# A change to a kernel

A Trainium2 kernel in Tile. Each change is traced through the code before it is run; then its result is given, and at the end why.

## The inputs

From the reference program:

~~~python
D_MODEL = 1024
BATCH = 1
SEQ = 1024
DEPTH = 1
CHUNK = 64
N_ATTN_HEADS = 8
HEAD_DIM = 64
ATTN_WIDTH = N_ATTN_HEADS * HEAD_DIM
CONV_GROUPS = 8
CONV_WIDTH_CH = 512
CONV_K = 3
Q_BLOCK = 128
FFN_HIDDEN = int(math.ceil(8 * D_MODEL / 3 / 256) * 256)
RMS_EPS = 1e-6
_COLS = [ATTN_WIDTH, ATTN_WIDTH, ATTN_WIDTH, N_ATTN_HEADS,
         CONV_WIDTH_CH, CONV_WIDTH_CH, CONV_WIDTH_CH,
         D_MODEL, D_MODEL]
IN_COLS = sum(_COLS)
_SPLITS = list(np.cumsum(_COLS)[:-1])
kernel_name = "hybrid_shortconv_fox_sandwich_block"
_drawn_inputs = setup_inputs
def setup_inputs(seed: int = 0) -> dict:
    key = jax.random.key(seed)
    ks = jax.random.split(key, 12)
    f32 = jnp.float32
    def nrm(k, shape, fan_in):
        return jax.random.normal(k, shape, f32) * (fan_in ** -0.5)
    def gain(k):
        return 1.0 + 0.05 * jax.random.normal(k, (DEPTH, D_MODEL), f32)
    return {
        "x": jax.random.normal(ks[0], (BATCH, SEQ, D_MODEL), f32),
        "norm_mix_pre": gain(ks[1]),
        "norm_mix_post": gain(ks[2]),
        "w_in": nrm(ks[3], (DEPTH, D_MODEL, IN_COLS), D_MODEL),
        "b_f": 2.0 + 0.5 * jax.random.normal(ks[4], (DEPTH, N_ATTN_HEADS), f32),
        "conv_w": nrm(ks[5], (DEPTH, CONV_K, CONV_WIDTH_CH), CONV_K),
        "w_branch": nrm(ks[6], (DEPTH, 2, ATTN_WIDTH, D_MODEL), ATTN_WIDTH),
        "w_out": nrm(ks[7], (DEPTH, D_MODEL, D_MODEL), D_MODEL),
        "norm_ffn_pre": gain(ks[8]),
        "norm_ffn_post": gain(ks[9]),
        "w_gate_up": nrm(ks[10], (DEPTH, D_MODEL, 2 * FFN_HIDDEN), D_MODEL),
        "w_down": nrm(ks[11], (DEPTH, FFN_HIDDEN, D_MODEL), FFN_HIDDEN),
    }
def setup_inputs(seed=0):
    import zlib
    import numpy as np
    out = dict(_drawn_inputs(seed))
    spreads = {}
    factors = {}
    for name, (base, spread) in spreads.items():
        noise = np.random.default_rng([zlib.crc32(name.encode()), seed]).standard_normal(out[name].shape)
        drawn = base * np.exp(spread * noise) if base else spread * noise
        out[name] = __import__('jax').numpy.asarray(drawn.astype(out[name].dtype))
    for name, factor in factors.items():
        out[name] = (out[name] * factor).astype(out[name].dtype)
    return out
~~~

## The kernel

This version passes the check below. Parts that the changes do not touch are left out, as marked.

~~~python
from collections import defaultdict, deque
from contextlib import ExitStack
from types import SimpleNamespace
import concourse.bass as bass
import concourse.tile as tile
from concourse import mybir
from concourse.masks import make_identity, make_upper_triangular
from concourse._compat import with_exitstack
F32 = mybir.dt.float32
F32R = mybir.dt.float32r
AF = mybir.ActivationFunctionType
ALU = mybir.AluOpType
PSUM = bass.MemoryType.PSUM
DRAM = bass.MemoryType.DRAM
P = 128
S = 1024
D = 1024
KT = D // P
ST = S // P
NC = 512
H = 8
HD = 64
AW = 512
FH = 2816
NF = FH // P
NK = NF // 2
NG = (NK + 1) // 2
EPS = 1e-6
BIG = 1e30
C_Q, C_K, C_V = 0, 512, 1024
C_GB, C_GC, C_HC = 1544, 2056, 2568
C_GATE_C, C_GATE_A = 3080, 4104
VF = AW + H
HV = VF // 2
TAIL = 4
NPRE = 11
# ... lines 37 to 54 left out
):
# ... lines 56 to 59 left out
        def __init__(self, name):
            self.name, self.engine = name, getattr(bass_nc, name)
        def __getattr__(self, name):
            def call(*args, **kw):
                ins = getattr(self.engine, name)(*args, **kw)
                if self.name in strict[0] and ins is not None:
                    tc.keep_in_program_order(ins)
                return ins
            return call
# ... lines 69 to 78 left out
    def pool(name, bufs=1, side="left", space=None):
        kw = dict(name=name, bufs=bufs)
        if space is not DRAM:
            kw["reuse_waits"] = "tile"
        if space is not None:
            kw["space"] = space
        else:
            kw["side"] = side
        stack = ExitStack()
        ctx.callback(stack.close)
        return stack.enter_context(tc.tile_pool(**kw)), stack.close
    def f32(ap):
        return ap.bitcast(F32)
    def add(o, a, b):
        nc.vector.tensor_tensor(o, a, b, op=ALU.add)
    def sub(o, a, b):
        nc.vector.tensor_tensor(o, a, b, op=ALU.subtract)
    def mul(o, a, b):
        nc.vector.tensor_tensor(o, a, b, op=ALU.mult)
    def pinned(call, *names):
        was, strict[0] = strict[0], names
        call()
        strict[0] = was
    def ahead(call, by=80):
        with tc.high_priority(offset=by):
            call()
    def copy(o, a):
        nc.scalar.activation(o, a, AF.Copy)
    def split(hi, lo, src):
        copy(hi, src)
        sub(lo, src, f32(hi))
    def mm3(ps, a, b, start, stop, **kw):
        ah, al = a
        bh, bl = b
        nc.tensor.matmul(ps, ah, bh, start=start, stop=False, **kw)
        nc.tensor.matmul(ps, ah, bl, start=False, stop=False, **kw)
        nc.tensor.matmul(ps, al, bh, start=False, stop=stop, **kw)
    cpool, _ = pool("const")
    stat, _ = pool("stat", 4, side="right")
    stat.tile([P, 56], F32, name="pad", bufs=1)
    dpool, _ = pool("dram", space=DRAM)
    c_dram = dpool.tile([H, S], F32, name="c_dram")
    v_dram = dpool.tile([S, AW], F32, name="v_dram")
    x2_dram = dpool.tile([S, D], F32, name="x2_dram")
    qk_dram = [dpool.tile([2, P, S], F32, name=f"qk_dram{j}") for j in range(4)]
    ya_dram = [dpool.tile([P, S], F32, name=f"ya_dram{m}") for m in range(4)]
    a_dram = {
        o: [dpool.tile([2, P, NC], F32, name=f"a_dram{o}{g}") for g in range(NG)]
        for o in ("A11", "A12", "A22", "S1", "S2", "S3", "S4")
    }
    pre_dram = [dpool.tile([2, P, NC], F32, name=f"pre_dram{f}") for f in range(NPRE)]
    ri_dram = [dpool.tile([2, S], F32, name=f"ri_dram{j}") for j in range(4)]
    wo_dram = dpool.tile([4, 4, P, 2, NC], F32, name="wo_dram")
    sg_dram = [dpool.tile([2, P, S], F32, name=f"sg_dram{d}") for d in range(8)]
    cw = cpool.tile([P, 4, 4], F32, name="cw")[:, :3, :]
    bf = cpool.tile([P, 2 * H], F32, name="bf")[:, :H]
    ff = cpool.tile([P, ST, H], F32, name="ff")
    ident = cpool.tile([P, P], F32, name="ident")
    make_identity(bass_nc, ident)
    tri = cpool.tile([P, P], F32, name="tri")
    make_upper_triangular(bass_nc, tri)
    ones = cpool.tile([P, P], F32, name="ones")
    nc.vector.memset(ones, 1.0)
    mask = cpool.tile([P, P], F32, name="mask")
    def bcast_row(row, p, **kw):
        g = p.tile([P, row.shape[-1]], F32, **kw)
        nc.sync.dma_start(g, row.partition_broadcast(P))
        return g
    def st_tile(name, w=1):
        return stat.tile([P, w], F32, tag=name, name=name)
    def rms_scale(ssq, rest=None, tile_=st_tile, w=1):
        return rms_finish(*rms_root(ssq, rest, tile_, w), tile_, w)
    def rms_root(ssq, rest=None, tile_=st_tile, w=1):
        va, sq = (tile_(n, w) for n in ("va", "sq"))
        eps = EPS if rest is None else rest
        nc.vector.tensor_scalar(va, ssq, 1.0 / D, eps, op0=ALU.mult, op1=ALU.add)
        if rest is None:
            nc.scalar.activation(sq, va, AF.Sqrt)
        else:
            nc.scalar.activation(sq, ssq, AF.Sqrt, scale=1.0 / D, bias=rest)
        return va, sq
    def rms_finish(va, sq, tile_=st_tile, w=1):
        r0 = tile_("r0", w)
        nc.vector.reciprocal(r0, sq)
        t0, r1 = (tile_(n, w) for n in ("t0", "r1"))
        if w == 1:
            nc.vector.scalar_tensor_tensor(t0, r0, va, r0, op0=ALU.mult, op1=ALU.mult)
        else:
            mul(t0, r0, va)
            mul(t0, t0, r0)
        nc.vector.tensor_scalar(t0, t0, -0.5, 1.5, op0=ALU.mult, op1=ALU.add)
        mul(r1, r0, t0)
        return r1
    zp, z_close = pool("z", side="right")
    def z_tile(name, dt=F32, w=S):
        return zp.tile([P, S], dt, tag="z", name=name, bufs=2)[:, :w]
    h_pool, h_close = pool("h1", side="right")
    def h_pair(name, shape):
        return [h_pool.tile(shape, F32R, name=f"{name}{t}") for t in "hl"]
# ... lines 178 to 184 left out
    ap.tile([P, 32], F32, name="pad")
# ... lines 186 to 188 left out
    def load_x(st):
        xt = ax.tile([P, D], F32, tag="x", name="xt", bufs=3)
        nc.sync.dma_start(xt, x2d[st * P : (st + 1) * P, :])
        return xt
    wrs = []
    def vf_tile(tag="vf", dt=F32):
        return ap.tile([P, VF + 8], dt, tag=tag, name=tag, bufs=6)[:, :VF]
    def wv_tile():
        k = len(wrs)
        wrs.append(
            ax.tile([P, VF], F32, tag="wr", name="wr", bufs=4) if k < 4 else vf_tile()
        )
    def load_wv(k):
        nc.sync.dma_start(wrs[k], win[k * P : (k + 1) * P, C_V : C_V + VF])
    strict[0] = engines
    ap.tile([P, D], F32, tag="hn", name="room", bufs=2)
# ... lines 205 to 207 left out
    gm = ax.tile([P, D], F32, name="gm")
# ... lines 209 to 221 left out
    wvh, wvl = (
        av.tile([P, KT, 2, HV + 12], F32R, name=n)[:, :, :, :HV] for n in ("wvh", "wvl")
    )
    spin = psa.tile([P, 4, P], F32, tag="mm", name="spin")
    for _ in range(33):
        nc.tensor.transpose(spin[:, 0, :], ident, ident)
    def split_wv(k, halves="hl"):
        wr = wrs[k].rearrange("p (n c) -> p n c", n=2)
        if "h" in halves:
            copy(wvh[:, k], wr)
        if "l" in halves:
            sub(wvl[:, k], wr, f32(wvh[:, k]))
    def norm_sum(st):
        xt = xq.popleft()
        hn = ap.tile([P, D], F32, tag="hn", name="hn", bufs=2)
        ssq = st_tile("ssq")
        nc.scalar.activation(hn, xt, AF.Square, accum_out=ssq)
        return xt, hn, ssq
    def norm_rest(st, xt, hn, rs):
        for c in (n1, n2) if st < 2 else (slice(0, D),):
            nc.vector.scalar_tensor_tensor(
                hn[:, c], xt[:, c], rs, gm[:, c], op0=ALU.mult, op1=ALU.mult
            )
        if st + 3 < ST:
            xq.append(load_x(st + 3))
        return hn
    def norm(st):
        xt, hn, ssq = norm_sum(st)
        return norm_rest(st, xt, hn, rms_scale(ssq))
    hraw = ah.tile([P, KT, NC], F32, name="hraw")
    def turned(hn, q):
        tp = psa.tile([P, 4, P], F32, tag="mm", name="tp")
        for k in range(4):
            kt = 4 * q + k
            nc.tensor.transpose(tp[:, k, :], hn[:, kt * P : (kt + 1) * P], ident)
        return tp
    def upper(st, tps):
        ss = slice(st * P, (st + 1) * P)
        ops = [tuple(t[:, :, ss] for t in b) for b in (hB11, hB21)]
        def rest():
            for q in range(2):
                copy(hraw[:, 4 * q : 4 * q + 4, ss], tps[q])
        return ops, rest
# ... lines 265 to 280 left out
        def rest():
            t12, t34 = (
                z_tile(n).rearrange("p (t k s) -> p t k s", t=2, k=4) for n in ("t12", "t34")
            )
            sub(t12[:, 0], b12, hraw[:, 0:4, ss])
            sub(t12[:, 1], tps[1], t12[:, 0])
            sub(t34[:, 0], tps[1], b12)
            sub(t34[:, 1], hraw[:, 4:8, ss], t12[:, 1])
            split(*(t[:, :, :, ss] for t in hT12), t12)
            split(*(t[:, :, :, ss] for t in hT34), t34)
        return [(b12h, b12l), bot], rest
    def w0_tiles():
        return [
            w0.tile([P, KT, P], dt, tag=n, name=n, bufs=1)
            for n, dt in (("r0", F32), ("h0", F32R), ("l0", F32R))
        ]
    PASSES = dict(hh=(0, wvh), lh=(1, wvh), hl=(0, wvl))
    def v_bank():
        return psa.tile([P, 2, NC], F32, tag="pv", name="pv", bufs=2)
    def v_mm(pv, ops, k, which, start=False, stop=False):
        half, w = PASSES[which]
        for n in range(2):
            nc.tensor.matmul(
                pv[:, n, :HV], ops[k // 4][half][:, k % 4, :], w[:, k, n, :],
                start=start, stop=stop,
            )
    def v_out(st, pv):
        vs = av.tile([P, VF + 8], F32, tag="vs", name="vs", bufs=2)[:, :VF]
        copy(vs.rearrange("p (n c) -> p n c", n=2), pv[:, :, :HV])
        nc.gpsimd.dma_start(v_dram[st * P : (st + 1) * P, :], vs[:, :AW])
        return lambda: add(ff[:, st, :], vs[:, AW:VF], bf)
# ... lines 312 to 326 left out
    def high(op, tp):
        copy(op[0], tp)
    def low(op, tp):
        sub(op[1], tp, f32(op[0]))
# ... lines 331 to 351 left out
    def v0(k, which, **kw):
        v_mm(pv0, op0, k, which, **kw)
# ... lines 354 to 383 left out
    def v1(k, which, **kw):
        v_mm(pv1, op1, k, which, **kw)
# ... lines 386 to 404 left out
    strict[0] = ("vector", "scalar")
    for st in range(2, ST):
        ops, rest = cur
        if st + 1 < ST:
            cur = turn(st + 1, hn)
        if st + 2 < ST:
            hn = norm(st + 2)
        if st == 2:
# ... lines 413 to 416 left out
        if st == 3:
# ... lines 418 to 420 left out
            )
        if st + 3 == ST:
            ax_close()
            w0, w0_close = pool("w0", side="right")
            r0, h0, l0 = w0_tiles()
            nc.sync.dma_start(r0, win[:, C_Q : C_Q + P].rearrange("(k p) m -> p k m", p=P))
            split(h0, l0, r0)
        if st + 1 == ST:
            strict[0] = ("vector", "scalar")
        v_tile(st, ops, rest if st + 1 == ST else None)
        if st + 1 < ST:
            rest()
        if st > 2:
# ... lines 434 to 439 left out
    def flat(t):
        return t.rearrange("p a b -> p (a b)")
    def kblk(t):
        return t.rearrange("p (a b) -> p a b", b=P)
    def wtile(tag, bufs, dt=F32, shape=(P, KT, P)):
        return wpool.tile(list(shape), dt, tag=tag, name=tag, bufs=bufs)
    def raw_t():
        return wtile("raw", 3)
    def hi_t():
        return wtile("hi", 4, F32R)
    def lo_t():
        return wtile("lo", 3, F32R)
    def s4_t():
        return wtile("s4", 1, F32, (P, 4, P))
    def s4h_t():
        return wtile("s4h", 2, F32R, (P, 4, P))
    def s4l_t():
        return wtile("s4l", 2, F32R, (P, 4, P))
    def kmaj(src):
        return src.rearrange("(k p) m -> p k m", p=P)
    LO, UP = slice(0, 4), slice(4, 8)
    def prep_first(src1, there=None):
        if there is None:
            r1 = raw_t()
            nc.sync.dma_start(r1, kmaj(src1))
            h1, l1 = hi_t(), lo_t()
            split(h1, l1, r1)
        else:
            r1, h1, l1 = there
        return dict(A11=(h1[:, LO], l1[:, LO]), A12=(h1[:, UP], l1[:, UP])), r1
# ... lines 470 to 492 left out
    def prep_pair(src1, src2):
        w, r1 = prep_first(src1)
        return {**w, **prep_rest(src2, r1)}
    def prep_rest_alone(src1, src2):
        r1 = raw_t()
        nc.sync.dma_start(r1, kmaj(src1))
        return prep_rest(src2, r1, True)
    def bank(psp, name):
        return psp.tile([P, NC], F32, tag="mm", name=name)
    def prod(ps, w, b, first):
        (ah, al), (bh, bl) = w, b
        kw = {} if first else dict(skip_group_check=True)
        for k in range(4):
            mm3(
                ps,
                (ah[:, k, :], al[:, k, :]),
                (bh[:, k, :], bl[:, k, :]),
                first and k == 0,
                k == 3,
                **kw,
            )
    def t_(tmp, name):
        return tmp.tile([P, NC], F32, tag=name, name=name)
    def strassen_firsts(ws, hb, psp, tmp):
        b1s = [bank(psp, "b1") for _ in ws]
        p1s = [t_(tmp, "c21") for _ in ws]
        for w, b1, p1 in zip(ws, b1s, p1s):
            prod(b1, w["A11"], hb[B11], True)
            copy(p1, b1)
        for w, b1 in zip(ws, b1s):
            prod(b1, w["A12"], hb[B21], False)
        return list(zip(b1s, p1s))
# ... lines 525 to 550 left out
    class Pairs:
        def __init__(self, srcs, prep=None):
            self.srcs = deque(srcs)
            self.q = deque()
            self.prep = prep or prep_pair
        def more(self):
            if self.srcs and len(self.q) < 2:
                self.q.append(self.prep(*self.srcs.popleft()))
        def get(self, more=True):
            while more and len(self.q) < 2 and self.srcs:
                self.more()
            return self.q.popleft()
    t0_, t0_close = pool("att0")
    pp, pp_close = pool("p", 2)
    pst, pst_close = pool("pst", space=PSUM)
    psm, psm_close = pool("psm", 6, space=PSUM)
    def wcols(c0):
        return win[:, c0 : c0 + P]
    jobs = [("qk", j, C_Q + j * P, C_K + j * P) for j in range(4)]
    for m in (0, 2):
        for i in (m, m + 1):
            jobs.append(("z", i, C_GC + i * P, C_HC + i * P))
        jobs.append(("gb", m, C_GB + m * P, C_GB + (m + 1) * P))
    jobs += [("gate", d, C_GATE_C + d * P, C_GATE_A + d * P) for d in range(8)]
    pairs = Pairs([(wcols(a), wcols(b)) for _, _, a, b in jobs[2:]])
    def forget_sums():
        tmp = s4_t().rearrange("p a b -> p (a b)").rearrange("p (n s h) -> n p s h", n=8, s=ST)
        names = ["na", "ea", "u1", "ln", "d1", "ru", "logf", "pre"]
        def ft(name):
            return tmp[names.index(name)]
        na = ft("na")
        nc.vector.scalar_tensor_tensor(na, ff, -1.0, ff, op0=ALU.mult, op1=ALU.min)
        ea = ft("ea")
        nc.scalar.activation(ea, na, AF.Exp)
        u1 = ft("u1")
        nc.vector.tensor_scalar(u1, ea, 1.0, None, op0=ALU.add)
        ln = ft("ln")
        nc.scalar.activation(ln, u1, AF.Ln)
        d1 = ft("d1")
        nc.vector.tensor_scalar(d1, u1, -1.0, None, op0=ALU.add)
        sub(d1, ea, d1)
        ru = ft("ru")
        nc.vector.reciprocal(ru, u1)
        mul(d1, d1, ru)
        add(ln, ln, d1)
        logf = ft("logf")
        nc.vector.scalar_tensor_tensor(logf, ff, 0.0, ln, op0=ALU.min, op1=ALU.subtract)
        pre = ft("pre")
        nc.gpsimd.memset(pre[:, 0, :], 0.0)
        for st in range(1, ST):
            add(pre[:, st, :], pre[:, st - 1, :], logf[:, st - 1, :])
        return logf, pre
    def forget_store(logf, pre):
        cps = bank(psm, "cps")[:, : ST * H].rearrange("p (s h) -> p s h", s=ST)
        nc.tensor.matmul(cps, tri, logf, start=True, stop=False)
        nc.tensor.matmul(cps, ones, pre, start=False, stop=True)
        cs_ = t0_.tile([P, H, ST], F32, name="cs_")
        copy(cs_, cps.rearrange("p s h -> p h s"))
        return cs_
    def forget_turn(cs_):
        ctp = bank(psm, "ctp")[:, :P]
        nc.tensor.transpose(ctp[: H * ST, :], cs_.rearrange("p h s -> p (h s)"), ident)
        cT = t0_.tile([H * ST, P], F32, name="cT")
        copy(cT, ctp[: H * ST, :])
        nc.gpsimd.dma_start(c_dram.rearrange("h (s p) -> (h s) p", p=P), cT)
    def cb_of(j, e, again=False):
        key = j, e, again
        if key not in cbs:
            p = t1 if j % 2 and not again else t0_
            cbs[key] = bcast_row(c_dram[2 * j + e], p, tag="cb", name="cb", bufs=2)
        return cbs[key]
    cbs, qks, stacks, vs_, rsums = {}, {}, {}, {}, {}
    def k_load(j):
        kl = flat(lo_t()) if j % 2 else z_tile("kl", F32R)
        nc.sync.dma_start(f32(kl), qk_dram[j][1])
        qks[j] = [None, kl]
    def q_load(j):
        qks[j][0] = flat(raw_t()) if j else z_tile("q0")
        nc.sync.dma_start(qks[j][0], qk_dram[j][0])
    def qk_tiles(j):
        stacks[j] = flat(hi_t()), flat(lo_t()), flat(hi_t()), qks[j][1]
    def split_q(j, c):
        qq, (qh, ql, _, _) = qks[j][0], stacks[j]
        nc.scalar.activation(qh[:, c], qq[:, c], AF.Copy, scale=-0.125)
        return lambda: nc.vector.scalar_tensor_tensor(
            ql[:, c], qq[:, c], -0.125, f32(qh[:, c]), op0=ALU.mult, op1=ALU.subtract
        )
    def split_k(j, c):
        _, _, kh, kl = stacks[j]
        copy(kh[:, c], f32(kl[:, c]))
        if c.stop == S:
            return lambda: sub(kl, f32(kl), f32(kh))
    def load_v(j):
        if j:
            t = t1.tile([P, ST, P], F32, tag="v", name="v", bufs=2)
        else:
            t = z_tile("v0").rearrange("p (s c) -> p s c", c=P)
        nc.sync.dma_start(
            t, v_dram[:, j * P : (j + 1) * P].rearrange("(s p) c -> p s c", p=P)
        )
        vs_[j] = t
    def qk(j, i):
        qh, ql, kh, kl = stacks[j]
        n = (i + 1) * P
        wide = n > NC
        sps = [pss.tile([P, 2, NC], F32, tag="S", name="sp", bufs=2) for _ in range(1 + wide)]
        parts = [(0, n // 2), (n // 2, n)] if wide else [(0, n)]
        qi = slice(i * P, (i + 1) * P)
        for b, (k0, k1) in enumerate(parts):
            for x, (q_, k_) in enumerate(((qh, kh), (qh, kl), (ql, kh))):
                for e in range(2):
                    r = slice(e * HD, (e + 1) * HD)
                    out_ = sps[e][:, b] if wide else sps[0][:, e]
                    nc.tensor.matmul(
                        out_[:, : k1 - k0], q_[r, qi], k_[r, k0:k1],
# ... lines 666 to 668 left out
    def groups(t):
        rows_ = steps[t][1]
        if len(rows_) == 1:
            return [[(rows_[0], 0)], [(rows_[0], 1)]]
        return [[(i, 0), (i, 1)] for i in rows_]
    def row_of(j, i, e):
        return cb_of(j, e, j == 3 and i > 3)
    def mask_of(t, i):
        j = steps[t][0]
        for e in range(2):
            c = row_of(j, i, e)[:, i * P : (i + 1) * P]
            nc.gpsimd.tensor_tensor(c, c, mask, op=ALU.add)
    def p_tile(t, e):
        if (t, e) not in ps_:
            if t == 1:
                ps_[t, e] = flat(wtile("sx", 1) if e else raw_t())
            else:
                ps_[t, e] = (t1 if t % 2 else t0_).tile([P, S], F32, tag="p", name="pt", bufs=2)
        return ps_[t, e]
    def p_cols(t, i, e):
        o = sum(x + 1 for x in steps[t][1] if x > i) * P
        return p_tile(t, e)[:, o : o + (i + 1) * P]
    def row_max(t, i, e):
        j = steps[t][0]
        n = (i + 1) * P
        sp, b = sps[t, i][e]
        cb = row_of(j, i, e)
        pt, nm = p_cols(t, i, e), st_tile("nm")
        if n <= NC:
            args = pt, sp[:, b, :n], cb[:, :n]
        else:
            args = (
                pt.rearrange("p (b k) -> p b k", b=2),
                sp[:, :, : n // 2],
                cb[:, :n].rearrange("p (b k) -> p b k", b=2),
            )
        nc.vector.tensor_tensor_reduce(
            *args, 1.0, 3e38, op0=ALU.add, op1=ALU.min, accum_out=nm
        )
        nms[t, i, e] = nm
    def expo(t, i, e):
        c = e * ST + i
        pt = p_cols(t, i, e)
        nc.scalar.activation(
            pt, pt, AF.Exp, bias=nms.pop((t, i, e)), scale=-1.0,
            accum_out=rsums[steps[t][0]][:, c : c + 1],
        )
    def turn_bank(t, e, half, engine):
        n = sum(i + 1 for i in steps[t][1])
        ks = range(4 * half, min(4 * half + 4, n))
        if not ks:
            return
        if (t, e) not in ptTs:
            ptTs[t, e] = (
                t1.tile([P, ST, P], F32, tag="pT", name="ptT", bufs=4)
                if t
                else raw_t()
            )
        tps = pss.tile([P, 4, P], F32, tag="T", name="tps", bufs=2)
        for k in ks:
            nc.tensor.transpose(
                tps[:, k - ks[0], :], ps_[t, e][:, k * P : (k + 1) * P], ident
            )
        o, a = ptTs[t, e][:, ks[0] : ks[-1] + 1, :], tps[:, : len(ks), :]
        def drain():
            if engine == "ACT":
                copy(o, a)
            else:
                nc.vector.tensor_copy(o, a)
        return drain
    steps = [(j, r) for j in range(3) for r in ((7,), (6,), (5,), (4,), (3, 2), (1, 0))]
    steps += [(3, r) for r in ((3, 2), (1, 0), (7,), (6,), (5,), (4,))]
    NU = len(steps)
    sps, nms, ps_, ptTs = {}, {}, {}, {}
    def step_qk(t):
        j, rows_ = steps[t]
        if j not in rsums:
            rsums[j] = t0_.tile([P, 4 * ST], F32, tag="rsum", name="rsum", bufs=2)[:, : 2 * ST]
        for i in rows_:
            sps[t, i] = qk(j, i)
    def last_pair(w):
        ma, mb = (pst.tile([P, NC], F32, tag=t, name=t) for t in ("ma", "mb"))
        def pr(ps, a, b, first):
            prod(ps, w[a], h1b[b], first)
        c21, c12, c22, c11 = (t_(pp, n) for n in ("c21", "c12", "c22", "so"))
        all_ = slice(0, S)
        mask_of(0, 7)
        nc.scalar.activation(warm, ones[:, 0:1], AF.Exp)
        pr(ma, "A11", B11, True)
        copy(c21, ma)
        pr(mb, "A12", B21, True)
        qk_tiles(0)
        lows = split_q(0, all_), split_k(0, all_)
        add(c11, c21, mb)
        for low in lows:
            low()
        load_v(0)
        pr(ma, "S2", T2, True)
        add(c12, c21, ma)
        pr(mb, "S1", T1, True)
        add(c22, c21, mb)
        step_qk(0)
        row_max(0, 7, 0)
        expo(0, 7, 0)
        row_max(0, 7, 1)
        expo(0, 7, 1)
        mask_of(1, 6)
# ... lines 776 to 794 left out
    def wo_load(n):
        k, c = divmod(n, 4)
        r, h, l = w0_tiles()
        for slot, (row, half) in enumerate(((k, 1), (k, 0), (4 + k, 0), (4 + k, 1))):
            c0 = half * NC + c * P
            pinned(
# ... lines 801 to 805 left out
        def cut():
            for o, a, b in ((4, 0, 1), (5, 3, 4), (6, 3, 0), (7, 2, 5)):
                sub(r[:, o], r[:, a], r[:, b])
            split(h[:, 4:], l[:, 4:], r[:, 4:])
        def store():
            for hl, t in enumerate((h, l)):
                nc.scalar.dma_start(
                    wo_dram[:, k, :, hl, c * P : (c + 1) * P].rearrange("o p m -> p o m"),
                    f32(t[:, 4:]),
                )
        return cut, store
    side = {}
    def do(f, *args):
        return lambda: f(*args)
# ... lines 820 to 823 left out
    for ij, (kind, j, _, _) in enumerate(jobs):
# ... lines 825 to 834 left out
        if ij < 2:
            if ij == 0:
                r1 = raw_t()
                nc.sync.dma_start(r1, kmaj(wcols(jobs[1][2])))
                t0_.tile([P, S], F32, tag="p", name="room", bufs=2)
                h1, l1 = (
                    kblk(t0_.tile([P, S], F32R, tag="cb", name=n, bufs=2)) for n in ("h1", "l1")
# ... lines 842 to 867 left out
        if kind == "qk":
            so = pp.tile([P, NC], F32, tag="so", name="so")
# ... lines 870 to 877 left out
        elif kind == "gb":
            for m, parts in ((j, (c11, c12)), (j + 1, (c21, c22))):
                zt = zts.pop(m)
                for n in range(2):
                    o = n * NC
                    ot = pp.tile([P, NC], F32, tag="so", name="ot")
# ... lines 884 to 897 left out
        else:
            so = c11
            strict[0] = ()
            if ij < len(jobs) - 1:
                so = pp.tile([P, NC], F32, tag="so", name="so")
# ... lines 903 to 915 left out
    um = um_pool.tile([P, KT, S], F32, name="um")
    yb_pool, yb_close = pool("yb", side="right")
    yb = yb_pool.tile([P, 4, S], F32, name="yb")
    tp_, tp_close = pool("att3")
    def halves_of(n):
        return [
            tp_.tile([P, 4, NC], F32R, tag=f"y{t}{n}", name=f"y{t}{n}", bufs=1) for t in "hl"
        ]
    ya2 = [halves_of(n) for n in range(2)]
    def sg_tile():
        return tp_.tile([P, NC], F32, tag="sg", name="sg", bufs=4)
    t1, t1_close = pool("att1")
    strict[0] = engines
    yas = {}
    def load_ya(n, m):
        yr = (wtile("sx", 1) if (n, m) == (1, 0) else raw_t()).rearrange(
            "p (m a) b -> p m (a b)", m=2
        )
        for x in range(2):
            nc.sync.dma_start(yr[:, x], ya_dram[m + x][:, (n1, n2)[n]])
            yas[n, m + x] = yr[:, x]
    def halve(hi, lo, src):
        copy(hi, src)
        return lambda: sub(lo, src, f32(hi))
    def split_ya(n, m):
        yh, yl = ya2[n]
        return halve(yh[:, m, :], yl[:, m, :], yas.pop((n, m)))
    was, sgs = {}, {}
    def load_wa(d):
        was[d] = s4_t()
        nc.sync.dma_start(
            was[d], w_branch[0, 0][:, d * P : (d + 1) * P].rearrange("(k p) m -> p k m", p=P)
        )
    def load_sg(d):
        for n, ns in enumerate((n1, n2)):
            sgs[d, n] = sg_tile()
            nc.sync.dma_start(sgs[d, n], sg_dram[d][0][:, ns])
    def split_wa(d):
        wh, wl = s4h_t(), s4l_t()
        r, was[d] = was[d], (wh, wl)
        return halve(wh, wl, r)
    def branch_a(d, n, psp, tag):
        ns = (n1, n2)[n]
        ps = psp.tile([P, NC], F32, tag=tag, name="pba")
        wh, wl = was[d]
        for k in range(4):
            mm3(
                ps, (wh[:, k, :], wl[:, k, :]), (ya2[n][0][:, k, :], ya2[n][1][:, k, :]),
                k == 0, k == 3,
            )
            yield None if k < 3 else lambda: mul(um[:, d, ns], sgs[d, n], ps)
    FILL = [(d, n) for n in range(2) for d in range(2)]
    FILL += [(d, n) for d in range(2, 6) for n in range(2)] + [(6, 0)]
    def filler():
        for d, n in FILL:
            yield from branch_a(d, n, pst, "mb")
    invs, rbs = {}, {}
    def inverse(j):
        invs[j] = st_tile("ri", 2 * ST)
        nc.vector.reciprocal(invs[j], rsums[j])
    def inverse_rows(j, psp, tag, bufs=1):
        tr = psp.tile([P, 4, P], F32, tag=tag, name="tr", bufs=bufs)[: 2 * ST, 0, :]
        nc.tensor.transpose(tr, invs[j], ident)
        def drain():
            rT = t1.tile([2 * ST, P], F32, tag="rT", name="rT", bufs=2)
            nc.vector.tensor_copy(rT, tr)
            for e in range(2):
                nc.sync.dma_start(
                    ri_dram[j][e].rearrange("(i p) -> i p", p=P), rT[e * ST : (e + 1) * ST, :]
                )
            rb = rbs[j] = tp_.tile([P, S], F32, tag="rb", name="rb", bufs=1)
            for e in range(2):
                nc.sync.dma_start(
                    rb[e * HD : (e + 1) * HD, :], ri_dram[j][e].partition_broadcast(HD)
                )
        return drain
    po = [None]
    def pv_pair(t):
        j, rows_ = steps[t]
        k0 = 0
        for i in rows_:
            if i % 4 == 3:
                po[0] = pst.tile([P, 4, P], F32, tag="ma", name="po")
            for k in range(i + 1):
                for e in range(2):
                    nc.tensor.matmul(
                        po[0][e * HD : (e + 1) * HD, i % 4, :],
                        vs_[j][:, k, e * HD : (e + 1) * HD],
                        ptTs[t, e][:, k0 + k, :],
                        start=(k == 0),
                        stop=(k == i),
                    )
            k0 += i + 1
            if i % 4 == 0:
                copy(
                    yb[:, j, i * P : (i + 4) * P].rearrange("p (a b) -> p a b", a=4),
                    po[0],
                )
    def divide(j, n):
        ns = (n1, n2)[n]
        mul(yb[:, j, ns], yb[:, j, ns], rbs[j][:, ns])
    fill = filler()
    units = {7: 2, 8: 2, 9: 4, 10: 4, 11: 4}
    units |= {12: 3, 13: 1, 14: 2, 15: 2, 16: 4, 17: 4}
    units |= {18: 2, 19: 2, 20: 3, 21: 1, 22: 2, 23: 2, 24: 4, 25: 4}
    wbr = {}
    wbh, wbl = [], []
    def load_kv(j):
        cb_of(j, 0)
        cb_of(j, 1)
        k_load(j)
        load_v(j)
    def load_wb(k):
        wbr[k] = flat(wtile("sx", 1) if k == 3 else raw_t())
        nc.sync.dma_start(wbr[k], w_branch[0, 1][k * P : (k + 1) * P, :])
    def split_wb(k):
        wbh.append(flat(hi_t()))
        wbl.append(z_tile("wbl", F32R) if k == 1 else flat(lo_t()))
        return halve(wbh[k], wbl[k], wbr[k])
    cuts, at = defaultdict(list), defaultdict(list)
    for j, k1_, k2_, q1_, q2_ in ((1, 2, 3, 4, 5), (2, 10, 10, 10, 11), (3, 14, 15, 16, 17)):
        cuts[k1_] += [do(qk_tiles, j), do(split_k, j, n1)]
        cuts[k2_].append(do(split_k, j, n2))
        cuts[q1_].append(do(split_q, j, n1 if j == 3 else n2))
        cuts[q2_].append(do(split_q, j, n2 if j == 3 else n1))
    for t, n, m in (
        (6, 0, 0), (6, 0, 1), (7, 0, 2), (7, 0, 3), (8, 1, 0), (9, 1, 1), (9, 1, 2), (9, 1, 3),
    ):
        cuts[t].append(do(split_ya, n, m))
    for d, t in enumerate((6, 8, 11, 13, 17, 20, 23, 25)):
        cuts[t].append(do(split_wa, d))
    for k, t in enumerate((20, 22, 24, 25)):
        cuts[t].append(do(split_wb, k))
    at[2].append(do(q_load, 1))
    for t, j in ((7, 2), (13, 3)):
        at[t] += [do(load_kv, j), do(q_load, j)]
    for t, n, m in ((2, 0, 0), (3, 0, 2), (3, 1, 0), (6, 1, 2)):
        at[t].append(do(load_ya, n, m))
    for d, t in enumerate((2, 6, 8, 11, 13, 17, 20, 23)):
        at[t].append(do(load_wa, d))
    for d, t in enumerate((3, 6, 10, 11, 15, 17, 21, 24)):
        at[t].append(do(load_sg, d))
    at[18] += [do(cb_of, 3, 0, True), do(cb_of, 3, 1, True)]
    for k in range(4):
        at[19].append(do(load_wb, k))
    rows = {9: 0, 14: 1, 20: 2}
    for t, j in rows.items():
        at[t - 1].append(do(inverse, j))
        for n in range(2):
            at[t + 2 + n].append(do(divide, j, n))
    load_kv(1)
    for t in range(2, NU + 2):
        turned = None
        now = groups(t) if t < NU else ([], [])
        back = t - 1 if t <= NU else None
        wide = back and sum(i + 1 for i in steps[back][1]) > 6
        if t < NU:
            step_qk(t)
        if t > 6:
            pv_pair(t - 2)
        if t in rows:
            turned = inverse_rows(rows[t], pst, "mb")
        if t == NU + 1:
            turned = inverse_rows(3, pss, "T", 2)
        if back:
            da = turn_bank(back, 0, 0, "ACT")
            db = turn_bank(back, 0, 1, "DVE")
            da()
        if t <= 6:
            pv_pair(t - 2)
        for i, e in now[0]:
            row_max(t, i, e)
        if t < NU and len(steps[t][1]) > 1:
            mask_of(t, steps[t][1][1])
        if turned:
            turned()
        if back and db:
            db()
        for i, e in now[0]:
            expo(t, i, e)
        if t == NU:
            inverse(3)
        lows = [f for f in (g() for g in cuts.pop(t, ())) if f]
        muls = [m for m in (next(fill, None) for _ in range(units.get(t, 0))) if m]
        if back:
            dc = turn_bank(back, 1, 0, "ACT" if wide else "DVE")
            dd = turn_bank(back, 1, 1, "DVE" if wide else "ACT")
        for i, e in now[1]:
            row_max(t, i, e)
        if back:
            dc()
            if dd:
                dd()
        for i, e in now[1]:
            expo(t, i, e)
        if t + 1 < NU:
            mask_of(t + 1, steps[t + 1][1][0])
        for f in lows + muls + at.pop(t, []):
            f()
    assert not at and not cuts and next(fill, None) is None, (at, cuts)
    pss_close()
    pst_close()
    psm, psm_close = pool("psm2", 8, space=PSUM)
    t1_close()
    def yb_split(n, ks):
        ns = (n1, n2)[n]
        for k in ks:
            split(yb2[n][0][:, k, :], yb2[n][1][:, k, :], yb[:, k, ns])
    for m in branch_a(KT - 1, 0, psm, "mm"):
        pass
    for n in range(2):
        nc.scalar.activation(sgs[KT - 1, n], sgs[KT - 1, n], AF.Sigmoid)
    m()
    yb2 = [halves_of(0)]
    for m in branch_a(KT - 2, 1, psm, "mm"):
        pass
    yb_split(0, (0, 1))
    m()
    for m in branch_a(KT - 1, 1, psm, "mm"):
        pass
    divide(3, 0)
    yb_split(0, (2, 3))
# ... lines 1138 to 1144 left out
    def x_tile(n, p=None):
        return (p or wx).tile([P, 2, 4, NC], F32R, tag=f"x{n}", name=f"x{n}", bufs=1)
    def both(t):
        return t[:, 0], t[:, 1]
    wo = [None] * 7
    def load_wo(o, k):
        nc.sync.dma_start(f32(wo[o][:, :, k, :]), wo_dram[o - T1, k])
    def cut_wo(w, ops):
        for h, (o, row, cols) in enumerate(ops):
            wr = w[:, (n1, n2)[h]]
            nc.sync.dma_start(wr, wout_d[row * P : (row + 1) * P, cols])
            split(*(wo[o][:, hl, row % 4, :] for hl in range(2)), wr)
    for n, o in enumerate((B11, B21, T2, T1)):
        wo[o] = x_tile(n)
    loads = [(o, k) for o in (T2, T1) for k in range(4)]
    PAIRS = ST // 2
    firsts, s3 = [None] * PAIRS, [None] * PAIRS
    def blocks(i):
        a, b = (slice(t * P, (t + 1) * P) for t in (2 * i, 2 * i + 1))
        return um[:, LO, a], um[:, UP, a], um[:, LO, b], um[:, UP, b]
    def first_ops(i, th, tl):
        a = slice(2 * i * P, (2 * i + 1) * P)
        if i:
            split(th, tl, um[:, :, a])
            firsts[i] = dict(A11=(th[:, LO], tl[:, LO]), A12=(th[:, UP], tl[:, UP]))
        else:
            firsts[i] = {}
            for o, src, h, l in zip(("A11", "A12"), blocks(i), th, tl):
                split(h, l, src)
                firsts[i][o] = h, l
    def minus(i, o, a, b, op=ALU.subtract):
        e = nc.vector if i else nc.gpsimd
        e.tensor_tensor(o, a, b, op=op)
    def sums(i, t):
        a11, a12, a21, a22 = blocks(i)
        s3[i] = t
        minus(i, t, a11, a21)
        minus(i, a21, a21, a22, ALU.add)
        minus(i, a11, a21, a11)
        minus(i, a12, a12, a11)
    for n in range(2):
        ns = slice(n * NC, (n + 1) * NC)
        for d in range(KT):
# ... lines 1188 to 1196 left out
            ps = psm.tile([P, NC], F32, tag="mm", name="pbb")
# ... lines 1198 to 1224 left out
    def st2(name, bufs=2):
        return ep.tile([P, 2], F32, tag=name, name=name, bufs=bufs)
    def scale2(ssq):
        return rms_scale(ssq, None, lambda n, w: st2(n), 2)
    def square(src, acc):
        junk = ep.tile([P, NC], F32, tag="junk", name="junk")
        nc.scalar.activation(junk, src, AF.Square, accum_out=acc)
    sx = wtile("sx", 1)
    for i in range(1, PAIRS):
        first_ops(i, hi_t(), lo_t())
        sums(i, ep.tile([P, 4, P], F32, name="s3") if i == 3 else sx[:, 4 * i - 4 : 4 * i])
    def load_xt(st):
        xt = ep.tile([P, D], F32, name="xt") if st % 3 == 2 else z_tile("xt")
        nc.gpsimd.dma_start(xt, x2d[st * P : (st + 1) * P, :])
        return xt
# ... lines 1240 to 1244 left out
    def first(i):
        b1s[i] = pk.tile([P, NC], F32, tag="p1", name="p1")
        prod(b1s[i], firsts[i]["A11"], wob[B11], True)
        t = raw_t() if i < 3 else ep.tile([P, KT, P], F32, name="keep")
        keeps.append(flat(t))
        copy(keeps[i][:, n2], b1s[i])
    def second(i):
        q = bank(psm, "q")
        prod(q, firsts[i]["A12"], wob[B21], True)
        add(keeps[i][:, n1], keeps[i][:, n2], q)
        square(keeps[i][:, n1], qas[i][:, 0:1])
# ... lines 1256 to 1270 left out
    def p_s2(i):
        prod(b1s[i], rests[i]["S2"], wob[T2], False)
        copy(keeps[i][:, n2], b1s[i])
    def p_s1(i):
        b3s[i] = bank(psm, "b3")
        prod(b3s[i], rests[i]["S1"], wob[T1], True)
    def p_s3(i):
        prod(b1s[i], rests[i]["S3"], wob[T3], False)
        c22s[i] = t_(fe, "c22")
        def keep():
            copy(c22s[i], b1s[i])
            add(c22s[i], c22s[i], b3s[i])
        ahead(keep)
        square(c22s[i], qbs[i][:, 1:2])
    def p_s4(i):
        prod(b3s[i], rests[i]["S4"], wob[B22], False)
        add(keeps[i][:, n2], keeps[i][:, n2], b3s[i])
        square(keeps[i][:, n2], qbs[i][:, 0:1])
    def p_a22(i):
        prod(b1s[i], rests[i]["A22"], wob[T4], False)
        square(b1s[i], qas[i][:, 1:2])
    def e_norm(i):
# ... lines 1293 to 1295 left out
        tt = keeps[i], ep.tile([P, D], F32, tag="t", name="tt", bufs=1)
        xp = [xts.popleft() for _ in range(2)]
        ssq = st2("ssq")
        for e, parts in enumerate(
            (((slice(0, D), keeps[i]),), ((n1, b1s[i]), (n2, c22s[i])))
        ):
# ... lines 1302 to 1310 left out
        for e in range(2):
            nc.vector.scalar_tensor_tensor(
                tt[e], xp[e], rs[:, e : e + 1], gpr, op0=ALU.mult, op1=ALU.mult
            )
            if 2 * i + 3 + e < ST:
                xts.append(load_xt(2 * i + 3 + e))
        turned.append(tt)
    def e_turn(i):
        for e in range(2):
            st = 2 * i + e
            ss = slice(st * P, (st + 1) * P)
            for q in range(2):
                tp = psm.tile([P, 4, P], F32, tag="mm", name="tp")
                def turns():
                    for k in range(4):
                        kt = 4 * q + k
                        nc.tensor.transpose(
                            tp[:, k, :], turned[i][e][:, kt * P : (kt + 1) * P], ident
                        )
# ... lines 1330 to 1338 left out
    for k in (0, 2):
        w = ep.tile([P, D], F32, tag="t", name="wr", bufs=1)
        cut_wo(w, ((B22, 4 + k, n2), (B22, 5 + k, n2)))
    def f_src(f):
        return wgu[:, f * P : (f + 1) * P], wgu[:, FH + f * P : FH + (f + 1) * P]
    FIRSTS = [*range(2, NPRE), 0, 1]
    begun, kept = {}, {}
    def f_begin(n, b1, p1):
        f = FIRSTS[n]
        w, _ = prep_first(f_src(f)[0])
        prod(b1, w["A11"], hb[B11], True)
        copy(p1, b1)
        if f > 1:
            nc.gpsimd.dma_start(pre_dram[f][0], p1)
        begun[n] = w, b1, p1
    def f_end(n, c11):
        f = FIRSTS[n]
        w, b1, p1 = begun.pop(n)
        prod(b1, w["A12"], hb[B21], False)
        copy(c11, b1)
        if f > 1:
            nc.gpsimd.dma_start(pre_dram[f][1], c11)
        else:
            kept[f] = p1, c11
    h2b11 = x_tile(1)
    hb = [both(h2b11)]
    def half_split(b, i):
        ss = slice(2 * i * P, (2 * i + 2) * P)
        split(hb[b][0][:, :, ss], hb[b][1][:, :, ss], um[:, (LO, UP)[b], ss])
    def h2_sums(sl):
        a = slice(sl * P, (sl + 1) * P)
        b = slice(NC + sl * P, NC + (sl + 1) * P)
        b11, b12 = um[:, 0:4, a], um[:, 0:4, b]
        b21, b22 = um[:, 4:8, a], um[:, 4:8, b]
        u, w = wtile("sx", 1), kblk(z_tile("w"))
        sub(u[:, LO], b12, b11)
        sub(u[:, UP], b22, u[:, LO])
        sub(w[:, LO], b22, b12)
        sub(w[:, UP], b21, u[:, UP])
        for o, t in ((T2, u[:, UP]), (T1, u[:, LO]), (T3, w[:, LO]), (T4, w[:, UP])):
            split(hb[o][0][:, :, a], hb[o][1][:, :, a], t)
# ... lines 1380 to 1404 left out
    def begin_early(f):
        if f == 2:
            raw_t()
        f_begin(f, pk.tile([P, NC], F32, tag="p1", name="b1"), early[f])
    def end_early(f):
        f_end(f, flat(s4_t()))
# ... lines 1411 to 1427 left out
    hch = hc_pool.tile([P, 4, NC], F32R, name="hch")
    hcl = hc_pool.tile([P, 4, NC], F32R, name="hcl")
    hb[B22] = hch, hcl
    def first_tile(n, name, slot):
        f = FIRSTS[n]
        return um[:, slot, (n1, n2)[f]] if f < 2 else t_(fp, name)
# ... lines 1434 to 1446 left out
    def pairs_of(t):
        return flat(t).rearrange("p (a b) -> p a b", a=2)
    def y_slot(f):
        return um[:, 4 * (f // 2 % 2) + f % 2, :]
    def y_sums(k):
        y1, y2 = y_slot(2 * k), y_slot(2 * k + 1)
        u = um[:, 4 * (k % 2) + 2 : 4 * (k % 2) + 4, :].rearrange("p a (b c) -> p (a b) c", b=2)
        ops = dict(A11=y1[:, n1], A12=y2[:, n1], A22=y2[:, n2])
        ops |= {f"S{n + 1}": u[:, n] for n in range(4)}
        add(ops["S1"], y1[:, n2], ops["A22"])
        sub(ops["S3"], ops["A11"], y1[:, n2])
        sub(ops["S2"], ops["S1"], ops["A11"])
        sub(ops["S4"], ops["A12"], ops["S2"])
        for o, t in ops.items():
            nc.gpsimd.dma_start(a_dram[o][k // 2][k % 2], t)
# ... lines 1462 to 1500 left out
    gfo = gp.tile([P, D], F32, name="gfo")
    tl = [gp.tile([P, 2, NC], F32, name=f"tl{g}") for g in range(NG)]
    gp.tile([P, D], F32, tag="x2", name="room", bufs=4)
    gp.tile([P, 2, NC], F32, tag="graw", name="room", bufs=4)
    tk = [gp.tile([P, 2, NC], F32, name=f"tk{g}") for g in range(NG)]
    count = {"raw": 0, "ops": 1}
    SETS = TAIL
    def cut(t, g):
        return t[:, : min(2, NK - 2 * g)]
    def g_tile(tag, bufs, dt=F32):
        return gp.tile([P, 2, NC], dt, tag=tag, name=tag, bufs=bufs)
    def d_raw():
        count["raw"] += 1
        n = count["raw"]
        return pairs_of(raw_t()) if n < 3 or n % 2 else g_tile("graw", 4)
    def d_ops():
        n = count["ops"] % SETS
        count["ops"] += 1
        hi = [
            pairs_of(hi_t()) if 2 * n + x < 4 else g_tile("ghi", 2 * SETS - 4, F32R)
            for x in range(2)
        ]
        lo = [
            pairs_of(lo_t()) if 2 * n + x < 3 else g_tile("glo", 2 * SETS - 3, F32R)
            for x in range(2)
        ]
        return (hi[0], lo[0]), (hi[1], lo[1])
    def load_w(h, cols, g, t=None):
        t = cut(d_raw() if t is None else t, g)
        nc.sync.dma_start(t, wd[h][:, 2 * g : min(2 * g + 2, NK), cols])
        return t
# ... lines 1532 to 1538 left out
            def then():
                if g == 0:
                    load_w(0, n1, g, k)
                sub(k, load_w(0, n2, g), k)
            return w, then
        if o == "T1":
            def then():
                load_w(1, n2, g, l)
                sub(k, l, k)
            return k, then
        if o == "B22":
            def then():
                load_w(0, n1, g, l)
                sub(l, k, l)
# ... lines 1553 to 1575 left out
    def get_down():
        while jobs_d and len(ready) < 3:
            ready.append(prep_down(*jobs_d.popleft()))
        return ready.popleft()
    def banks():
        return [bank(psm, "pd") for _ in range(4)]
    def down(acc, ops, k, sl, start, stop, first):
        (ah, al), (bh, bl) = ops
        ss = slice(sl * P, (sl + 1) * P)
        kw = {} if first else dict(skip_group_check=True)
        mm3(
            acc[sl], (ah[:, k, ss], al[:, k, ss]), (bh[:, k, :], bl[:, k, :]),
            start, stop, **kw,
        )
# ... lines 1590 to 1607 left out
    def quarter(slot):
        return [um[:, slot + sl // 2, (sl % 2) * NC : (sl % 2 + 1) * NC] for sl in range(4)]
    p1, c22, c11, c12 = (quarter(s_) for s_ in (4, 6, 0, 2))
    def wide(name, w=4):
        return gp.tile([P, w], F32, name=name)
    sums = {n: wide(f"sum_{n}") for n in ("c11", "c12", "c22", "c21", "both", "rest")}
    wide("pad", 80)
    def sq_scale(o, c, key, sl):
        junk = gp.tile([P, NC], F32, tag="junk", name="junk", bufs=2)
        nc.scalar.activation(junk, c, AF.Square, accum_out=sums[key][:, sl : sl + 1])
        mul(o, c, gfo[:, n1 if key in ("c11", "c21") else n2])
    def load_x2(tile_):
        xt = gp.tile([P, D], F32, tag="x2", name="x2t", bufs=4)
        nc.sync.dma_start(xt, x2_dram[tile_ * P : (tile_ + 1) * P, :])
        return xt
    def finish(tile_, xt, rs, parts):
        for ns, c in parts:
            nc.vector.scalar_tensor_tensor(c, c, rs, xt[:, ns], op0=ALU.mult, op1=ALU.add)
            nc.sync.dma_start(o2d[tile_ * P : (tile_ + 1) * P, ns], c)
    rs0, xts0 = [], []
    def rows_0(sl):
        if sl == 0:
            for t in range(4):
                xts0.append(load_x2(t))
                sq_scale(c12[t], c12[t], "c12", t)
            add(sums["both"], sums["c11"], sums["c12"])
            rs0.append(rms_scale(sums["both"], None, wide, 4))
        finish(sl, xts0[sl], rs0[0][:, sl : sl + 1], ((n1, c11[sl]), (n2, c12[sl])))
    xts1 = []
    def rows_1(sl):
        xts1.append(load_x2(4 + sl))
        sq_scale(c22[sl], c22[sl], "c22", sl)
        if sl == 3:
            nc.vector.tensor_scalar(
                sums["rest"], sums["c22"], 1.0 / D, EPS, op0=ALU.mult, op1=ALU.add
            )
    def last(sl):
        sq_scale(p1[sl], xb[sl], "c21", sl)
        one = slice(sl, sl + 1)
        rs = rms_scale(sums["c21"][:, one], sums["rest"][:, one])
        finish(4 + sl, xts1[sl], rs, ((n2, c22[sl]), (n1, p1[sl])))
    def to(dst, how, *src):
        return lambda sl: how(dst[sl], *(t[sl] for t in src))
# ... lines 1651 to 1669 left out
_INS = [
# ... lines 1671 to 1673 left out
_OUTS = [((1, S, D), "float32")]
def kernel(**inputs):
# ... lines 1676 to 1684 left out
    for name in _INS:
        a = _np.ascontiguousarray(inputs[name])
        arrays[f"in_{name}_dram"] = a
        args.append(
            nc.dram_tensor(
# ... lines 1690 to 1692 left out
    for i, (shape, dtype) in enumerate(_OUTS):
        dt = _mybir.dt.from_np(_np.dtype(dtype))
        args.append(nc.dram_tensor(f"out_{i}_dram", shape, dt, kind="ExternalOutput").ap())
# ... lines 1696 to 1700 left out
~~~

## The check

Each version is built for the chip and then run in the instruction-level simulator with its race detector on. The run must end, and the outputs must be finite and agree with the reference within bounds. A version can fail by a data race, a semaphore race, a deadlock, NaN or inf, wrong values, a read of memory that it has not written, or a refusal by the build. The simulator fills memory that was never written with NaN and refuses most reads of bytes that still belong to an earlier tile. Tile gives a tile its slot at its first write; tiles of one tag take their slots in the order in which the code first writes them, while other ready work may be reordered; a deadlock over slots is found when the kernel is built.

## Change 1, to the kernel above

~~~diff
--- before.py
+++ after.py
@@ -610,7 +610,7 @@
     def forget_turn(cs_):
         ctp = bank(psm, "ctp")[:, :P]
         nc.tensor.transpose(ctp[: H * ST, :], cs_.rearrange("p h s -> p (h s)"), ident)
-        cT = t0_.tile([H * ST, P], F32, name="cT")
+        cT = t0_.tile([H * ST, P], F32, tag="cT", name="cT")
         copy(cT, ctp[: H * ST, :])
         nc.gpsimd.dma_start(c_dram.rearrange("h (s p) -> (h s) p", p=P), cT)
     def cb_of(j, e, again=False):
@@ -720,7 +720,7 @@
             return
         if (t, e) not in ptTs:
             ptTs[t, e] = (
-                t1.tile([P, ST, P], F32, tag="pT", name="ptT", bufs=4)
+                t1.tile([P, ST, P], F32, tag="pT", name="ptT", bufs=6)
                 if t
                 else raw_t()
             )
@@ -977,7 +977,7 @@
         tr = psp.tile([P, 4, P], F32, tag=tag, name="tr", bufs=bufs)[: 2 * ST, 0, :]
         nc.tensor.transpose(tr, invs[j], ident)
         def drain():
-            rT = t1.tile([2 * ST, P], F32, tag="rT", name="rT", bufs=2)
+            rT = t0_.tile([H * ST, P], F32, tag="cT", name="rT")[: 2 * ST]
             nc.vector.tensor_copy(rT, tr)
             for e in range(2):
                 nc.sync.dma_start(
@@ -1015,9 +1015,13 @@
         ns = (n1, n2)[n]
         mul(yb[:, j, ns], yb[:, j, ns], rbs[j][:, ns])
     fill = filler()
-    units = {7: 2, 8: 2, 9: 4, 10: 4, 11: 4}
-    units |= {12: 3, 13: 1, 14: 2, 15: 2, 16: 4, 17: 4}
-    units |= {18: 2, 19: 2, 20: 3, 21: 1, 22: 2, 23: 2, 24: 4, 25: 4}
+    units = {7: 2, 8: 4, 9: 2, 10: 5, 11: 3}
+    units |= {12: 4, 13: 1, 14: 3, 15: 1, 16: 5, 17: 2}
+    units |= {18: 3, 19: 1, 20: 3, 21: 1, 22: 3, 23: 1, 24: 4, 25: 4}
+    def due(t):
+        if t < 8:
+            return [t - 2]
+        return [t - 3, t - 2] if t % 2 else []
     wbr = {}
     wbh, wbl = [], []
     def load_kv(j):
@@ -1042,7 +1046,7 @@
         (6, 0, 0), (6, 0, 1), (7, 0, 2), (7, 0, 3), (8, 1, 0), (9, 1, 1), (9, 1, 2), (9, 1, 3),
     ):
         cuts[t].append(do(split_ya, n, m))
-    for d, t in enumerate((6, 8, 11, 13, 17, 20, 23, 25)):
+    for d, t in enumerate((6, 7, 11, 13, 17, 20, 23, 25)):
         cuts[t].append(do(split_wa, d))
     for k, t in enumerate((20, 22, 24, 25)):
         cuts[t].append(do(split_wb, k))
@@ -1072,7 +1076,8 @@
         if t < NU:
             step_qk(t)
         if t > 6:
-            pv_pair(t - 2)
+            for u in due(t):
+                pv_pair(u)
         if t in rows:
             turned = inverse_rows(rows[t], pst, "mb")
         if t == NU + 1:
@@ -1082,7 +1087,8 @@
             db = turn_bank(back, 0, 1, "DVE")
             da()
         if t <= 6:
-            pv_pair(t - 2)
+            for u in due(t):
+                pv_pair(u)
         for i, e in now[0]:
             row_max(t, i, e)
         if t < NU and len(steps[t][1]) > 1:
~~~

### Trace

1. The hunks, in order.
 - `cT` gets an explicit tag "cT" in `t0_` (SBUF, one buffer).
 - Tag "pT" in `t1` goes from 4 to 6 buffers of `[P, ST, P]`.
 - `rT` leaves `t1` (two buffers) for tag "cT" in `t0_`, as rows `[: 2 * ST]` of a 64-row tile.
 - `units` is redistributed, and `due(t)` is added.
 - `split_wa(1)` moves from t=8 to t=7.
 - Both `pv_pair(t - 2)` calls become loops over `due(t)`. These touch PSUM tag "ma" (`po`) and reads of `ptTs`; `units` drives PSUM tag "mb".

2. The "cT" tag. `cT` is `[64, 128]` fp32 and so is the new tile, so the slot keeps its size. Does `rT` overwrite `cT` too early? `cT` is read only by the gpsimd store to `c_dram`, issued right after its copy, and the slot passes on after that access. Later `rT` tiles (t=9, 14, 20, 25) are each read only by the two `ri_dram` stores in the same `drain`, so a single buffer costs a wait and no cycle. The DVE copy writes 16 partitions from 16 partitions of `tr`, and the slices `e * ST : (e + 1) * ST` stay within those 16. This hunk is sound.

3. Space. "pT" adds 2 x 8 x 128 x 4 = 8192 bytes per partition, and `rT` gives back 2 x 512. `t1` thus grows by about 7 KiB. The full sum needs pools in left-out lines and cannot be formed.

4. `due(t)` by hand. NU = 18 + 6 = 24 and t runs from 2 to 25. For t=2..7 it gives 0..5. t=8 gives nothing, t=9 gives 6 and 7, t=11 gives 8 and 9, and t=25 gives 22 and 23. Every step appears once, in order, so `po` still begins at i%4 == 3 and is copied at i%4 == 0.
 - Are `ptTs` live too long? At t=8 step 7 is turned while step 6 is still unread: four tiles of "pT". At t=9 `pv_pair(6)` and `pv_pair(7)` precede `turn_bank(8, ...)`. Six buffers cover it.
 - `divide(1, n)` at t=16 and 17 needs `yb` of j=1, complete with step 11 at t=13, as before. `load_v(3)` runs in `at[13]`, after that same `pv_pair(11)`. Nothing is read before its write here.

5. Count of `units`. `FILL` has 4 + 8 + 1 = 13 groups of 4 yields, 52 in all. New sums: 16 + 16 + 20 = 52. The closing assertion `next(fill, None) is None` holds.

6. Are operands ready for the moved units? Cumulative counts after each t: 7:2, 8:6, 9:8, 10:13, 11:16, 12:20, 13:21, 14:24, 15:25, 16:30, 17:32, 18:35, 19:36, 20:39, 21:40, 22:43, 23:44, 24:48, 25:52. Group 1 (d=1, n=0) starts with unit 4, at t=8. `split_wa(1)` is now at t=7 and its low half runs in `lows` at the end of t=7, so both halves are written before unit 4. `load_wa(1)` is in `at[6]`, after the low half of `wa[0]` has read the single "s4" slot. Group 2 (n=1) starts at t=10, after `split_ya(1, 3)` at t=9. For s4h/s4l slots, `split_wa(2)` at t=11 needs units 0..11 issued, and 13 are. `split_wa(6)` at t=23 needs unit 39, issued by t=21. Operand readiness closes.

7. The accumulator bank. `branch_a` does `ps = psp.tile([P, NC], F32, tag=tag, name="pba")` with `pst` and "mb". `pool("pst", space=PSUM)` uses the default `bufs=1`, so "mb" has one slot. The reader of a group is the lambda `mul(um[:, d, ns], sgs[d, n], ps)` yielded at k=3, and the loop collects it:
 `muls = [m for m in (next(fill, None) for _ in range(units.get(t, 0))) if m]`
 It is called only in `for f in lows + muls + at.pop(t, [])`, at the end of the iteration. Can one iteration run past a group's end? The old cumulative counts were 2, 4, 8, 12, 16, 19, 20, 22, 24, 28, 32 and so on: no iteration crossed a multiple of 4. The new t=8 runs units 2, 3, 4, 5 and crosses 4.

8. t=8 followed through. Units 2 and 3 finish group 0; its `mul` is held. Unit 4 issues the first matmul of group 1's `ps`, which needs the "mb" slot, so it waits for group 0's release, which depends on that `mul`. Issued before the `mul` are `dc`, on ACT, and `dd`, on DVE: back=7, step 7 has `i + 1 = 7`, so `wide` is true and `dd` is a `tensor_copy`. `dd` reads transposes issued on TensorE after unit 4. With program order kept, TensorE stands at unit 4 and waits for `mul`. VectorE stands at `dd`, ahead of `mul`, and waits for transposes behind unit 4. That is a cycle.

9. A second place, at t=9. `inverse_rows(rows[t], pst, "mb")` issues the transpose into `tr`, also tag "mb", before the filler runs. Six units are done by then, so group 1 still lacks units 6 and 7. The transpose waits for group 1's release, which needs the matmuls of units 6 and 7 and their `mul`, all later on TensorE. In program order TensorE waits on itself. The old count after t=8 was 4, a group end; after t=13 it was 20, where now it is 21, so t=14 has the same fault. Crossings like step 8's recur at t=10 (8 to 13) and t=16 (25 to 30).

10. Could reordering free it? `strict[0] = engines` is set before this loop, and the wrapper calls `tc.keep_in_program_order(ins)` for engines named there. The definition of `engines` is in left-out lines. Elsewhere the code writes `("vector", "scalar")` when it wants only those two, which suggests that `engines` holds TensorE too. If TensorE were free, units 6 and 7 could pass the transpose. The second use of a one-slot tag before the first tile's last reader is traced is a fact of the printed lines either way.

11. Weighing. `due`, the tag merge, the operand order and the unit count hold. The single "mb" slot does not: it is asked for again at t=8 before its reader is issued, and at t=9 before the open group's own matmuls. The forecast is a slot deadlock, found by the build. Space in `t1` remains a smaller, unsummed risk.

Verdict before the run: it deadlocks (chance of passing: 6 in 100).

### Result

The version deadlocked.

~~~text
DeadlockException: Deadlock detected!
Tile pba_4247 (needed by I-4248, InstMatmult from kernel.py::64) is waiting for a slot of tag 'mb' of pool 'pst' (bufs=1); all of that tag's slots are held by pba_4171.
If the tiles on a line above must be live at the same time, raise bufs= for their tag or give some of them another tag.
  line 1702, in kernel: with _tile.TileContext(nc) as tc:
~~~

## Trying a fix

Steps 7 and 8 found it. Group 0's pba_4171 holds the one slot of tag 'mb'; group 1's pba_4247 needs it for matmul I-4248 before the held mul is issued. The changed units set this off; step 9's inverse_rows places and the later crossings need mending too.

~~~diff
--- before.py
+++ after.py
@@ -1016,6 +1016,6 @@
         mul(yb[:, j, ns], yb[:, j, ns], rbs[j][:, ns])
     fill = filler()
-    units = {7: 2, 8: 4, 9: 2, 10: 5, 11: 3}
-    units |= {12: 4, 13: 1, 14: 3, 15: 1, 16: 5, 17: 2}
+    units = {7: 2, 8: 2, 9: 4, 10: 4, 11: 4}
+    units |= {12: 3, 13: 1, 14: 3, 15: 1, 16: 4, 17: 4}
     units |= {18: 3, 19: 1, 20: 3, 21: 1, 22: 3, 23: 1, 24: 4, 25: 4}
     def due(t):
~~~

The cumulative counts are 2, 4, 8, 12, 16, 19, 20, 23, 24, 28, 32, 35, 36, 39, 40, 43, 44, 48, 52. No iteration passes a group end, and t=9, 14 and 20 start at one. Group 2 ends at t=10, before split_wa(2) needs its slot. The batched due, six pT buffers and shared cT stay. The main risk is the unsummed space: t1 still grows by 7 KiB. That leaves a pass likely, not certain. Chance of passing: 77 in 100.

The patched version passed the check.

The run confirms that no iteration outruns the "mb" slot and that the larger `t1` fits; nothing ran on a chip. The patch cures the fault for the check. It gives up part of the redistribution: `units` for t=7 to 13, 16 and 17 are the original ones again, so t=9, 11 and 17 carry four units beside two PV pairs. The moved `split_wa(1)` stays, though no run tested it alone.

## Why change 1 failed

The rule comes from the code and the message: a tag with one slot can start its next group only when the last reader of the previous one has finished. Here that reader is a `mul` held in `muls` until the iteration's end. With program order kept, `dd` stands ahead of it on VectorE and needs transposes that stand behind the waiting matmul on TensorE. The kernel before the change had the same lines; its `units` never passed a group end within one iteration, and they stood at one wherever `inverse_rows` asked for "mb".

On a chip. The build stops while the instructions are being ordered, so no program exists and nothing reaches a chip.

The trace in hindsight. The forecast was right. Steps 7 and 8 decided it.

Step 9 has a false phrase: it places the `mul` "later on TensorE" with the matmuls of units 6 and 7, but `mul` is a VectorE instruction; the wait it describes follows from those matmuls alone.

The cycle in step 8 rested on left-out lines, since `engines` is not printed; step 10 said so. The message settles that the slot was not freed by reordering.

Step 9's second fault, `tr` asked for inside an open group at t=9 and t=14, was not the one reported. The patched version does not have it: its counts before t=9, 14 and 20 are 4, 20 and 36. It keeps six "pT" buffers and passes, so the space doubt closes.

To carry over. When work units that share a one-slot PSUM tag are redistributed over loop iterations and the reader of each group is deferred to the iteration's end, sum the units and look for an iteration that starts a new group after finishing one. Such an iteration is safe only if nothing that must issue before the deferred reader waits for work behind the new group's first write. Check too that every other user of the tag falls on a group end whose reader has already been issued, and that its own reader is issued before the next group starts, unless the same test shows that no cycle forms.
